# A change to a kernel

A Trainium2 kernel in raw Bass. Each change is traced through the code before it is run; then its result is given, and at the end why.

## The inputs

From the reference program:

~~~python
D_MODEL = 1024
BATCH = 1
SEQ = 256
DEPTH = 2
N_MIXERS = 2
N_META = 16
N_HEADS = 16
QK_NOPE_DIM = 64
QK_ROPE_DIM = 32
QK_HEAD_DIM = QK_NOPE_DIM + QK_ROPE_DIM
V_HEAD_DIM = 64
Q_LORA_RANK = 384
KV_LORA_RANK = 256
ROPE_THETA = 10000.0
Q_BLOCK = 128
POOL_WINDOWS = (2, 4, 8, 16)
N_POOL_GROUPS = len(POOL_WINDOWS)
POOL_GROUP_DIM = D_MODEL // N_POOL_GROUPS
D_FF = 2816
CONV_WIDTH = 3
NORM_EPS = 1e-6
N_MLA_LAYERS = len(range(0, DEPTH, N_MIXERS))
N_POOL_LAYERS = DEPTH - N_MLA_LAYERS
DEPTH_2 = 1
GLA_HEADS = 4
GLA_DK = 64
GLA_DV = 128
GLA_QK_DIM = GLA_HEADS * GLA_DK
GLA_V_DIM = GLA_HEADS * GLA_DV
GATE_RANK = 16
GATE_NORMALIZER = 16.0
CHUNK = 64
CONV_DIM = 512
IN_SPLITS = (GLA_QK_DIM, GLA_QK_DIM, GLA_V_DIM, GLA_V_DIM, GATE_RANK, CONV_DIM, CONV_DIM, CONV_DIM)
IN_DIM = sum(IN_SPLITS)
MIX_DIM = GLA_V_DIM + CONV_DIM
FFN_HIDDEN = int(math.ceil(8 * D_MODEL / 3 / 256) * 256)
PLE_DIM = 256
_drawn_inputs = setup_inputs
def setup_inputs(seed=0):
    out = dict(first_inputs(seed))
    for name, value in second_inputs(seed + 1).items():
        if name != "x":
            out[name + "_2"] = value
    return out
def setup_inputs(seed=0):
    import zlib
    import numpy as np
    out = dict(_drawn_inputs(seed))
    spreads = {}
    factors = {'ffn_conv_b': 4.541, 'b_gate_2': 7.221, 'gn_g_2': 7.096, 'ln2_g_2': 3.187, 'ln3_g_2': 8.0}
    for name, (base, spread) in spreads.items():
        noise = np.random.default_rng([zlib.crc32(name.encode()), seed]).standard_normal(out[name].shape)
        drawn = base * np.exp(spread * noise) if base else spread * noise
        out[name] = __import__('jax').numpy.asarray(drawn.astype(out[name].dtype))
    for name, factor in factors.items():
        out[name] = (out[name] * factor).astype(out[name].dtype)
    return out
~~~

## The kernel

This version passes the check below. Parts that the changes do not touch are left out, as marked.

~~~python
from contextlib import ExitStack
import numpy as np
import concourse.bass as bass
from concourse import mybir
F32 = mybir.dt.float32
F32R = mybir.dt.float32r
BF16 = mybir.dt.bfloat16
I32 = mybir.dt.int32
# ... lines 9 to 15 stand in the diff
DC = D // P
META, SEQ = 16, 256
T1 = META + SEQ
HISTORY = 2
FF = 2816
FC = FF // P
NH, NOPE, ROPE, VD = 16, 64, 32, 64
# ... lines 23 to 25 left out
QT = [(0, 96), (96, 96), (192, 80)]
# ... lines 27 to 32 left out
SCALE = float(NOPE + ROPE) ** -0.5
# ... lines 34 to 41 left out
SLOT = 24 * P
UV_BANKS = (6, 7, 4, 5, 6, 7)
UQN_BANKS = UK_BANKS = (5, 1, 2, 3, 4, 0, 5, 1)
UQR_BANKS = (2, 3, 4, 0)
UQN_PARTS = ((0, 1), (1, 3), (3, 5), (5, 8))
# ... lines 47 to 53 stand in the diff
def token_tiles(T):
    n = -(-T // P)
# ... lines 56 to 60 left out
SQUARES_IN_M = {"a0": T1, "f0": T1, "a1": T1, "f1": SEQ + HISTORY, "g": SEQ, "out": SEQ}
# ... lines 62 to 65 left out
    at = 0
# ... lines 67 to 89 left out
FIRST_UNIT, FIRST_BLOCK, UNITS, BLOCKS = {}, {}, [], []
for _name, _units, _tiles, _blocks, _eng in STREAM:
    FIRST_UNIT[_name], FIRST_BLOCK[_name] = len(UNITS), len(BLOCKS)
# ... lines 93 to 99 left out
        UNITS.append(dict(name=_name, u=_u, tiles=_tiles, first=len(BLOCKS) - _blocks, blocks=_blocks))
# ... lines 101 to 113 left out
    first = n
# ... lines 115 to 117 left out
def vector_cols(n):
    if not pool_share(n):
        return UNITS[n]["tiles"] * P
    return UNITS[n]["tiles"] * P // 3 if UNITS[n]["name"] == "uqn" else (3 * UNITS[n]["tiles"] // 4) * P
# ... lines 122 to 132 left out
    def step(self, name=None):
        self.n += 1
        if name is not None:
            self.marks[name] = (self.engine, self.n, self.label if self.i is not None else None)
        return self.sem, 1
    def now(self):
        return self.sem, self.n if self.i is None else self.i * self.stride + self.n
def program(nc, dram, marks, final):
    ctx = ExitStack()
    with ctx:
        def sb(name, shape, dt=F32, stack=None):
            return (stack or ctx).enter_context(nc.sbuf_tensor(name, shape, dt))
# ... lines 145 to 147 left out
        def done(name, i=None):
            engine, n, loop = marks.get(name, ("scalar", 1, None))
            stride = marks.get(("stride", engine, loop), 1)
            if final and name not in marks:
                raise KeyError(name)
            if isinstance(i, tuple):
                i, n = i[0], n - i[1] * stride
            return step_sems[engine], n if i is None else i * stride + n
        products = sem("products")
        high_parts, low_parts_v, low_parts_g = sem("high_parts"), sem("low_parts_v"), sem("low_parts_g")
        freed = {"v": sem("freed_v"), "a": sem("freed_a")}
        loaded = [sem("weights_loaded_0"), sem("weights_loaded_1")]
# ... lines 160 to 163 left out
        p_in = sem("p_in")
        p_weights_in = sem("p_weights_in")
# ... lines 166 to 168 left out
        raw = [sb(f"raw{s}", [P, SLOT]) for s in range(2)]
        wh = [sb(f"w_high{s}", [P, SLOT], F32R) for s in range(2)]
        wl = [sb(f"w_low{s}", [P, SLOT], F32R) for s in range(2)]
# ... lines 172 to 174 left out
        h = sb("h", [P, DC, T1])
        m = sb("m", [P, DC, T1])
        uh = sb("u_high", [P, DC, T1], F32R)
        ul = sb("u_low", [P, DC, T1], F32R)
        acc = sb("acc", [P, 1, 3 * P])
        sq = sb("sq", [P, 2, 3 * P])
        rows = sb("r_rows", [P, T1])
        nt = sb("norm_t", [P, 8])
        eps_w = sb("eps_weights", [P, P])
        over = sb("mean_weights", [P, len(MEAN_OF)])
# ... lines 185 to 190 left out
        cv = sb("conv_out", [P, 2, T1])
        xf = sb("x_full", [P, T1])
        p_products = sb("p_products", [P, DC, SEQ])
        mla = ExitStack()
        Q = sb("q_heads", [P, NH, T1], stack=mla)
# ... lines 196 to 198 left out
        xh = sb("x_high", [P, FC, T1], F32R)
        xl = sb("x_low", [P, FC, T1], F32R)
# ... lines 201 to 211 left out
        rc = sb("row_inv", [96, 3, 3], stack=att)
        Pp = sb("probs", [96, 3, 560], stack=att)
        mask_b = sb("causal_bf16", [96, 96], BF16, stack=att)
        ident_b = sb("ident_bf16", [96, 96], BF16, stack=att)
        PT = sb("probs_t", [96, 2, 528], stack=att)
        att.close()
        pl = ExitStack()
        pz = sb("pool_z", [P, 3, D], stack=pl)
# ... lines 220 to 225 stand in the diff
        suf = sb("gla_suf", [P, 512])
        eq = sb("gla_exp_pre", [P, 512])
# ... lines 228 to 236 left out
        bank = [ctx.enter_context(nc.psum_tensor(f"bank{b}", [P, 512], F32)) for b in range(8)]
# ... lines 238 to 242 left out
        def whole(n):
            return p_raw
        def pcol(name, j=0, n=1):
            return par[:, bass.ds(PCOLS[name] + j, n)]
# ... lines 247 to 253 stand in the diff
        def first_pieces():
            w = UNITS[0]["tiles"] * P // PIECES
            return [slice(p * w, (p + 1) * w) for p in range(PIECES)]
        @block.sync
        def _(sp):
            sp.dma_start(par[:, 0:DC], dram["par"][:, 0:DC]).then_inc(gains_in, 16)
            for p, cols in enumerate(first_pieces()):
                sp.dma_start(h[:, 2 * p:2 * p + 2, :], dram["h0"][:, 2 * p:2 * p + 2, :]).then_inc(h_in[p], 16)
                sp.dma_start(first_weights[:, cols], dram["w_dq"][0, :, cols])\
                    .then_inc(loaded[0] if p == PIECES - 1 else pieces_in[p], 16)
            sp.dma_start(ident[:, :], dram["ident"]).then_inc(ident_in, 16)
# ... lines 265 to 276 left out
            for name, units, tiles, _, _ in STREAM:
                n0, cols, src = FIRST_UNIT[name], tiles * P, dram["w_" + name]
# ... lines 279 to 308 left out
                else:
# ... lines 310 to 313 left out
                    with sp.Fori(0, (units - apart) // 2) as i:
                        for k in range(apart, apart + 2):
                            n = 2 * i + (n0 + k)
                            slot_free(n, pool_share(n0 + k - 2))
                            sp.dma_start(raw[(n0 + k) % 2][:, 0:cols], src[2 * i + k, :, :])\
                                .then_inc(loaded[(n0 + k) % 2], 16)
                if name == "down0":
                    sp.wait_ge(*done("att out 7 low"))
                    sp.dma_start(wm[:, :, :], dram["window_means"]).then_inc(tables_in, 16)
                    sp.dma_start(p_raw, dram["w_pproj"][0, :, :]).then_inc(p_weights_in, 16)
                    sp.wait_ge(*done(f"x full 0 {FC}"))
                    sp.dma_start(cv[:, :, 0:SEQ], dram["p_t"]).then_inc(p_in, 16)
                if name == "down1":
                    sp.wait_ge(*done("post1 sums"))
                    sp.dma_start(lmask[:, :, :], dram["lmask"]).then_inc(tables_in, 16)
                    for half in range(2):
                        sp.dma_start(wgu[64 * half:64 * half + 16, :], dram["wgu"]).then_inc(tables_in, 16)
            for c in range(0, DC - 2, 2):
                sp.wait_ge(*done(f"final {c + 1}"))
                sp.dma_start(dram["out"][:, c:c + 2, :], m[:, c:c + 2, 0:SEQ]).then_inc(out_written, 16)
            sp.wait_ge(*done(f"final {DC - 2}"))
            sp.dma_start(dram["out"][:, DC - 2, :], m[:, DC - 2, 0:SEQ]).then_inc(out_written, 16)
            sp.wait_ge(out_written, 16 * (DC // 2 + 1))
        def first_half(n):
            return vector_cols(n) // P // 2 * P
# ... lines 339 to 351 left out
        def _(pe):
            S = Steps("tensor", step_sems["tensor"], marks)
            def parts_ready(n, i=None):
                at = n + 1 if i is None else 2 * i + (n + 1)
                pe.wait_ge(high_parts, at)
                pe.wait_ge(low_parts_v, at)
                if pool_share(n):
                    pe.wait_ge(low_parts_g, at)
            def bank_free(b, i=None, stride=0):
                before = BLOCKS[b]["before"]
                if before is not None:
                    x = BLOCKS[before]
                    pe.wait_ge(freed[x["eng"]], x["freed"] if i is None else i * stride + x["freed"])
            def three(out, hi, lo, rhi, rlo, start, stop):
                nc.tensor.matmul(out, hi, rhi, start=start, stop=False)
                nc.tensor.matmul(out, hi, rlo, start=False, stop=False)
                return nc.tensor.matmul(out, lo, rhi, start=False, stop=stop)
            def weights(n, j):
                return wh[n % 2][:, j * P:(j + 1) * P], wl[n % 2][:, j * P:(j + 1) * P]
            def unit(n, T, xs, chunk_ready=None, middle=None, i=None, order=None, first_low=None, between={}):
# ... lines 372 to 379 left out
                for at, k in enumerate(order or range(kc)):
# ... lines 381 to 390 left out
                    if low_ready is not None:
                        for b in range(nb):
                            hi, lo = weights(n, k * nb + b)
# ... lines 394 to 396 left out
                    for b in range(nb):
                        hi, lo = weights(n, k * nb + b)
# ... lines 399 to 404 left out
            def whole_unit(n, T, h_ready):
                U = UNITS[n]
# ... lines 407 to 410 left out
                for k in range(kc):
                    h_ready(k)
                    for b in range(nb):
                        tile = slice((k * nb + b) * P, (k * nb + b + 1) * P)
                        last = nc.tensor.matmul(bank[BLOCKS[U["first"] + b]["bank"]][:, 0:T], whole(n)[:, tile], h[:, k, 0:T],
# ... lines 416 to 421 stand in the diff
                bank_free(b)
                for _ in range(times):
                    nc.tensor.matmul(bank[BLOCKS[b]["bank"]][:, 0:T1], whole(n)[:, 0:P], whole(n)[:, 0:T1], start=True, stop=True)
            def blocks_in_turn(n, T, operands, kc, first_low=None, first=0, middle=None, between={}):
                U = UNITS[n]
                if first_low is not None:
                    pe.wait_ge(*done(first_low))
                for b in range(U["blocks"]):
# ... lines 430 to 434 left out
                    for k in range(kc):
                        hi, lo = weights(n, k * U["blocks"] + b)
# ... lines 437 to 471 left out
            def norm_rows(name, outs, first=0, signal=None):
                pe.wait_ge(*done(f"{name} inverse"))
                w = norm_height(name)
                for c, out in enumerate(outs):
                    unit_rows = ident if name in BY_SQRT else row_ident
                    last = nc.tensor.matmul(out, ny[0:w, first + c:first + c + 1].to_broadcast([w, P]),
                                            unit_rows[0:w, 0:out.shape[1]], start=True, stop=True)
                last.then_inc(*S.step(signal or f"{name} rows"))
            def keep_busy(n, times):
                b, at = UNITS[n]["first"], first_half(n)
                parts_ready(n)
                bank_free(b)
                for _ in range(times):
                    nc.tensor.matmul(bank[BLOCKS[b]["bank"]][:, 0:T1], wh[n % 2][:, at:at + P], wh[n % 2][:, at:at + T1],
                                     start=True, stop=True)
# ... lines 487 to 489 left out
            def keep_busy_early(n):
                b = UNITS[n]["first"]
                bank_free(b)
                for _ in range(2):
                    nc.tensor.matmul(bank[BLOCKS[b]["bank"]][:, 0:P], ones[:, :], ones[:, :], start=True, stop=True)
            def token_rows(b, n, at=0):
                return [bank[b][:, at + t0:at + t0 + w] for t0, w in token_tiles(n)]
            def latent_rows(b, at=0):
                return [bank[b][:, at + t0:at + t0 + n] for t0, n in TILES]
            def u_ready(name):
                def wait(c):
                    i, k = (c // 2, c % 2) if name == "e" and c < DC - 2 else (None, c)
                    pe.wait_ge(*done(f"{name} u high {k}", i))
                    pe.wait_ge(*done(f"{name} u low {k}", i))
                return wait
            def high_then_low(name):
                return (lambda c: pe.wait_ge(*done(f"{name} u high {c}")),
# ... lines 507 to 521 stand in the diff
                    for k in range(2):
                        unit(n0 + 2 + k, T, us, i=i)
            def ffn_down(l, T):
# ... lines 525 to 532 left out
                with pe.Fori(0, (DC - 2 - ahead) // 2) as i:
                    for k in range(2):
                        unit(n0 + 2 + k, T, (xh, xl), i=i)
                if l < 2:
                    name, n = f"fpost{l}", -(-T // P)
# ... lines 538 to 546 stand in the diff
            pe.wait_ge(*done("constants"))
            n = FIRST_UNIT["dq"]
# ... lines 549 to 699 left out
            last_sums("post0", len(TILES))
            keep_busy_whole(FIRST_UNIT["up0"], 1)
            norm_rows("post0", token_rows(R_BANK, T1))
            keep_busy_whole(FIRST_UNIT["up0"], 2)
# ... lines 704 to 710 stand in the diff
            def pooled(c, tiles, low):
                half, at = c // 4, slice(c * 256, c * 256 + 256)
                for t in tiles:
                    t0, nt_ = QT[t]
# ... lines 715 to 728 left out
                    if c % 4 == 3:
                        last.then_inc(products, 1)
# ... lines 731 to 735 left out
            high_ready, low_ready = high_then_low("a1")
            for c in range(DC):
                tiles = range(len(QT) - c // 4)
                if c < DC // 2:
# ... lines 740 to 745 stand in the diff
                pooled(c, tiles, True)
            pe.wait_ge(*done(f"a1 acc {DC - 3}"))
            nc.tensor.matmul(bank[NORM_BANK][:, 0:len(QT)], eps_w[:, :], ones[:, 0:len(QT)], start=True, stop=False,
                             skip_group_check=True)
            tile_sums(None, acc[:, 0, :])
            for c in (DC - 2, DC - 1):
                pe.wait_ge(*done(f"a1 sq {c}"))
                last = tile_sums(c, m[:, c, :], c == DC - 1)
            last.then_inc(*S.step("a1 sums"))
# ... lines 755 to 758 left out
            for c in range(DC):
                g, z = c // 2, first + c // 4 * len(QT)
                for b in range(z, z + len(QT)) if c % 4 == 0 else ():
                    pe.wait_ge(freed[BLOCKS[b]["eng"]], BLOCKS[b]["freed"])
                b = first + 2 * len(QT) + c
                bank_free(b)
                for t, (t0, nt_) in enumerate(QT):
                    last = nc.tensor.matmul(bank[BLOCKS[b]["bank"]][:, t0:t0 + WIN_COLS[t]],
                                            pz[0:nt_, t, c * P:(c + 1) * P],
# ... lines 768 to 799 stand in the diff
            keep_busy(FIRST_UNIT["gin_a"], 11)
            def level(l):
                if l == DIAGONAL:
                    pe.wait_ge(freed["v"], BLOCKS[FIRST_BLOCK["gin_k"] + 1]["freed"])
# ... lines 804 to 906 left out
        def _(act):
            S = Steps("scalar", step_sems["scalar"], marks)
            def high(n, i=None, first=None, middle=None):
                cols, U = UNITS[n]["tiles"] * P, UNITS[n]
                at = 16 * (n // 2 + 1)
                act.wait_ge(loaded[n % 2], at if i is None else 16 * i + at)
                if n >= 2:
                    at = through(n - 2)
                    act.wait_ge(products, at if i is None else i * 2 * UNITS[n - 2]["blocks"] + at)
                split = first_half(n) if first else 0
                if first:
                    nc.scalar.activation(wh[n % 2][:, 0:split], raw[n % 2][:, 0:split], ACT.Copy).then_inc(*S.step(first))
                if middle:
                    middle()
                nc.scalar.activation(wh[n % 2][:, split:cols], raw[n % 2][:, split:cols], ACT.Copy).then_inc(high_parts, 1)
# ... lines 922 to 931 left out
            def square(name, c, src, T, sem_and_1, k=None, i=None):
                if name in SQUARES_IN_M:
                    nc.scalar.activation(m[:, c, 0:T], src, ACT.Square).then_inc(*sem_and_1)
                    return
                if i is not None and name != "e":
                    act.wait_ge(*done(f"{name} acc {k}", (i, 1)))
                elif i is not None:
                    pass
                elif c >= 2 and name in LOOPED:
                    act.wait_ge(*done(f"{name} acc {c % 2}", (DC - 4) // 2))
                elif c >= 2:
                    act.wait_ge(*done(f"{name} acc {c - 2}"))
                nc.scalar.activation(sq[:, (c if k is None else k) % 2, 0:T], src, ACT.Square).then_inc(*sem_and_1)
            def rms(name, n):
                act.wait_ge(*done(f"{name} sums"))
                w = norm_height(name)
                nc.scalar.activation(nt[0:w, 0:n], bank[NORM_BANK][0:w, 0:n], ACT.Sqrt).then_inc(*S.step(f"{name} rms"))
            def load_table(func):
                nc.scalar.activation(warm[:, :], ident[:, 0:1], func).then_inc(*S.step())
            def u_high(name, c, T, t0, gain, k=None, i=None):
                label = c if k is None else k
                if i is not None:
                    act.wait_ge(*done(f"{name} acc {k}", (i, 1)))
                nc.scalar.activation(uh[:, c, 0:T], h[:, c, t0:t0 + T], ACT.Copy, scale=pcol(gain, c))\
                    .then_inc(*S.step(f"{name} u high {label}"))
                square(name, c, h[:, c, t0:t0 + T], T, S.step(f"{name} sq {label}"), k, i)
# ... lines 958 to 1003 left out
            def ffn_down(l):
# ... lines 1005 to 1012 left out
                for c in range(DC - 2, DC):
# ... lines 1014 to 1023 stand in the diff
                act.wait_ge(products, through(n - 2))
                for c in range(DC // 2):
                    cs = slice(c * 256, (c + 1) * 256)
                    nc.scalar.activation(pool_weights[:, cs], raw[n % 2][:, cs], ACT.Copy, scale=pcol("mix_pre1", c))\
                        .then_inc(*S.step())
                nc.scalar.activation(wh[n % 2][:, at:2 * at], raw[n % 2][:, at:2 * at], ACT.Copy).then_inc(high_parts, 1)
# ... lines 1030 to 1043 left out
            cols = first_pieces()[PIECES - 1]
# ... lines 1045 to 1095 left out
            for s in range(NH + 4):
# ... lines 1097 to 1107 left out
                if s < NH:
                    act.wait_ge(*done(f"neg max {s}"))
                    X, Y = bank[s % 2], bank[2 + s % 2]
                    for t, src in enumerate((X[0:96, 0:96], X[0:96, 96:288], Y[0:80, 0:T1])):
                        nq, at, w = QT[t][1], (0, 96, 288)[t], src.shape[1]
                        step = S.step(f"exp {s}")
                        nc.scalar.activation(Pp[0:nq, s % 3, at:at + w], src, ACT.Exp, bias=nb[0:nq, s % 2, t:t + 1],
                                             scale=SCALE, accum_out=sm[0:nq, s % 3, t:t + 1]).then_inc(*step)
# ... lines 1116 to 1133 left out
            for c in range(DC):
                act.wait_ge(*done(f"f0 h {c}"))
                u_high("f0", c, T1, 0, "ffn_pre0")
# ... lines 1137 to 1156 stand in the diff
                b, nt_ = FIRST_BLOCK["pool"] + half * len(QT) + t, QT[t][1]
                block_done(b)
                nc.scalar.activation(pz[0:nt_, t, half * 512:(half + 1) * 512], bank[BLOCKS[b]["bank"]][0:nt_, :],
                                     ACT.Copy, scale=nr[0:nt_, t:t + 1]).then_inc(freed["a"], 1)
            n = FIRST_UNIT["pool"]
            for c in range(DC):
                b = FIRST_BLOCK["pool"] + 2 * len(QT) + c
                block_done(b)
                nc.scalar.activation(post1_square(c), bank[BLOCKS[b]["bank"]][:, 0:T1], ACT.Square,
# ... lines 1166 to 1181 stand in the diff
            for c in range(DC):
                act.wait_ge(*done(f"g h {c}"))
                u_high("g", c, T, META, "ln1")
# ... lines 1185 to 1300 left out
        def _(dve):
# ... lines 1302 to 1317 left out
            def u_low(name, c, T, t0, gain, k=None, i=None):
                label = c if k is None else k
                dve.wait_ge(*done(f"{name} u high {label}", i))
                nc.vector.scalar_tensor_tensor(ul[:, c, 0:T], h[:, c, t0:t0 + T], pcol(gain, c),
                                               uh[:, c, 0:T].bitcast(F32), ALU.mult, ALU.subtract)\
                    .then_inc(*S.step(f"{name} u low {label}"))
# ... lines 1324 to 1358 left out
            def tiles_of(T):
                return -(-T // P)
# ... lines 1361 to 1366 left out
                nc.vector.tensor_tensor(out, bank[BLOCKS[b]["bank"]][:, 0:T], rows[:, 0:T], ALU.mult)\
# ... lines 1368 to 1370 left out
            def add_post(name, nxt, gain, T, t0, unit):
                Tm = SEQ if name == "fpost1" else T1
                norm(name, tiles_of(Tm))
                dve.wait_ge(*done(f"{name} rows"))
                spare = 3 * (unit % 2) + 2
                normed = bank[NORM_BANK][:, 64:64 + Tm], bank[spare][:, 0:Tm]
                def scale(c):
                    nc.vector.tensor_tensor(normed[c % 2], m[:, c, 0:Tm], bank[R_BANK][:, 0:Tm], ALU.mult)\
                        .then_inc(*S.step(f"{name} normed {c}"))
                scale(0)
                for c in range(DC + 1):
                    if c == 1:
                        u_low(nxt, 0, T, t0, gain)
                    if c < DC:
                        dve.wait_ge(*done(f"{name} normed {c}"))
                        nc.vector.tensor_tensor(h[:, c, T1 - Tm:T1], h[:, c, T1 - Tm:T1], normed[c % 2], ALU.add)\
                            .then_inc(*S.step(f"{nxt} h {c}"))
                    if c + 1 < DC:
                        scale(c + 1)
                    if c > 1:
                        u_low(nxt, c - 1, T, t0, gain)
                half, cols, at = first_half(unit), vector_cols(unit), unit % 2
                dve.wait_ge(high_parts, unit + 1)
                def low_half(cs, signal):
                    nc.vector.tensor_tensor(wl[at][:, cs], raw[at][:, cs], wh[at][:, cs].bitcast(F32), ALU.subtract)\
                        .then_inc(*signal)
                low_half(slice(0, half), S.step(f"{nxt} next low"))
                low_half(slice(half, cols), (low_parts_v, 1))
            def ffn_up(l, T, conv, name, skip=0):
                n0, T_in = FIRST_UNIT[f"up{l}"], T + skip
                def first_in():
# ... lines 1402 to 1408 stand in the diff
                    low(n0 + 2, None, f"first high {l} 0")
                    keep_rows(name, T_in)
# ... lines 1411 to 1422 left out
                def turn(j, place, before):
                    k, i = place
# ... lines 1425 to 1431 stand in the diff
                        if before is not None:
                            x_full(place, before)
# ... lines 1434 to 1459 left out
            def ffn_down_lows(l):
# ... lines 1461 to 1463 left out
                        low(n0 + k + 2, i)
# ... lines 1465 to 1470 stand in the diff
                                        ALU.subtract).then_inc(low_parts_v, 1)
# ... lines 1472 to 1478 left out
            nc.vector.memset(sq[:, :, :], 0.0).then_inc(*S.step())
# ... lines 1480 to 1498 left out
            norm("a0", tiles_of(T1))
# ... lines 1500 to 1573 left out
                    nc.vector.tensor_tensor(m[:, 4 * hf + q4, :], bank[BLOCKS[b]["bank"]][:, 0:T1], rope[:, hf, :],
                                            ALU.mult).then_inc(*signal)
# ... lines 1576 to 1580 left out
                nc.vector.tensor_copy(V[0:nq, t, half * 512:(half + 1) * 512], bank[BLOCKS[b]["bank"]][0:nq, :])\
# ... lines 1582 to 1643 left out
            norm("post0", tiles_of(T1))
# ... lines 1645 to 1668 left out
            norm("f0", tiles_of(T1))
# ... lines 1670 to 1676 left out
            norm("fpost0", tiles_of(T1))
            dve.wait_ge(*done("fpost0 rows"))
            n = FIRST_UNIT["down0"] + DC + 1
            normed = bank[NORM_BANK][:, 64:64 + T1], bank[3 * (n % 2) + 2][:, 0:T1], xf[:, 0:T1]
# ... lines 1681 to 1685 left out
            def add_fpost0(c):
                dve.wait_ge(*done(f"fpost0 normed {c}"))
                nc.vector.tensor_tensor(h[:, c, :], h[:, c, :], normed[c % 3], ALU.add).then_inc(*S.step(f"a1 h {c}"))
# ... lines 1689 to 1691 left out
            for c in range(1, DC):
                if c + 1 < DC:
                    scale_fpost0(c + 1)
                add_fpost0(c)
# ... lines 1696 to 1711 stand in the diff
                b, nt_ = FIRST_BLOCK["pool"] + half * len(QT) + t, QT[t][1]
# ... lines 1713 to 1730 stand in the diff
            add_post("fpost1", "g", "ln1", T, META, FIRST_UNIT["down1"] + DC + 1)
            norm("g", tiles_of(T))
# ... lines 1733 to 1737 left out
                nc.vector.scalar_tensor_tensor(gq[:, pair * T:(pair + 1) * T], bank[BLOCKS[b + 1 + pair]["bank"]][:, 0:T],
                                               float(GDK) ** -0.5, rows[:, 0:T], ALU.mult, ALU.mult)\
# ... lines 1740 to 1875 left out
                nc.vector.tensor_tensor(h[:, c, META:T1], h[:, c, META:T1], bank[BLOCKS[b]["bank"]][:, 0:T], ALU.add)\
# ... lines 1877 to 1935 left out
        def _(pool):
            S = Steps("pool", step_sems["pool"], marks)
            def low(n, i=None):
# ... lines 1939 to 1941 left out
                pool.wait_ge(high_parts, n + 1 if i is None else 2 * i + (n + 1))
                nc.gpsimd.tensor_tensor(wl[n % 2][:, at], raw[n % 2][:, at], wh[n % 2][:, at].bitcast(F32),
                                        ALU.subtract).then_inc(low_parts_g, pool_counts(n))
            def clear(after, start=EPS_SHARE):
                pool.wait_ge(*done(f"{after} sums"))
                nc.gpsimd.memset(acc[:, 0, 0:T1], start).then_inc(*S.step())
# ... lines 1948 to 1954 stand in the diff
                x = m[:, c, 0:T] if name in SQUARES_IN_M else post1_square(c) if name == "post1" else sq[:, label % 2, 0:T]
                nc.gpsimd.tensor_tensor(acc[:, a, 0:T], acc[:, a, 0:T], x, ALU.add).then_inc(*step)
# ... lines 1957 to 1996 left out
            clear("f0")
            down(0, T1)
# ... lines 1999 to 2007 stand in the diff
            low(FIRST_UNIT["pool"] + 2)
            clear("post1")
# ... lines 2010 to 2069 left out
    cols = []
# ... lines 2071 to 2118 left out
        for i, (t0, n) in enumerate(TT):
# ... lines 2120 to 2126 left out
def kernel(**inputs):
# ... lines 2128 to 2131 left out
    for final in (False, True):
        nc = bacc.Bacc("TRN2", target_bir_lowering=False, num_devices=1)
        dram = {name: nc.dram_tensor(f"{name}_dram", a.shape, mybir.dt.from_np(a.dtype), kind="ExternalInput").ap()
                for name, a in arrays.items()}
        dram["out"] = nc.dram_tensor("out_dram", (P, DC, SEQ), F32, kind="ExternalOutput").ap()
# ... lines 2137 to 2140 left out
~~~

## The check

Each version is built for the chip and then run in the instruction-level simulator with its race detector on. The run must end, and the outputs must be finite and agree with the reference within bounds. A version can fail by a data race, a semaphore race, a deadlock, NaN or inf, wrong values, a read of memory that it has not written, or a refusal by the build. The simulator fills memory that was never written with NaN and refuses most reads of bytes that still belong to an earlier tile. The race detector takes semaphore waits and drains, with what follows from them, as order. Queue order serves between TensorE's matmuls and transposes, except in the row-tile case below; on another engine it does not order a compute instruction's write after an earlier compute instruction's read, whatever the distance. It also counts as data races, when nothing orders them, two engines on one PSUM bank and 32-partition quadrant, reads included; two matmuls from different row tiles of one tiling mode into one bank and quadrant; and two Pool instructions in which different Q7 cores both read or both write the same 16 partitions, the cores being counted from each operand's start partition. A wait on an engine's compute instruction covers its earlier compute instructions. Most reads of SBUF or PSUM bytes last written under another tensor's name are refused, padding included.

## Change 1, to the kernel above

~~~diff
--- before.py
+++ after.py
@@ -9,7 +9,7 @@
 ALU = mybir.AluOpType
 ACT = mybir.ActivationFunctionType
 AX = mybir.AxisListType.X
-BY_SQRT = ("a0", "cq", "ck", "a1", "post0", "f0", "fpost0", "post1", "fpost1", "out")
+BY_SQRT = ("a0", "cq", "ck", "a1", "post0", "f0", "fpost0", "post1", "f1", "fpost1", "out")
 LOOPED = ("e", "fpost0", "fpost1")
 P = 128
 D = 1024
@@ -47,7 +47,7 @@
 BANKS = {"uv": UV_BANKS, "uk": UK_BANKS, "uqn": UQN_BANKS, "uqr": UQR_BANKS}
 WO_BANKS = ((0, 2), (1, 3), (4, 5), (0, 2))
 NORM_BANK, R_BANK = 6, 7
-EMBEDDING_BANKS = (1, 2, 3, 4)
+EMBEDDING_BANKS = (1, 0, 2, 3)
 GUESS, GUESS_A, GUESS_B = 0x5F1FFFF9, 0.703952253, 2.38924456
 FACTOR = -GUESS_A * 3.0 / 8.0
 PIECES = DC // 2
@@ -220,6 +220,12 @@
         wm = sb("window_means", [P, 4, WIN], stack=pl)
         pool_sq = sb("pool_squares", [P, DC, T1], stack=pl)
         pl.close()
+        pp = ExitStack()
+        p_wh = sb("p_weights_high", [P, 2 * DC * P], F32R, stack=pp)
+        p_wl = sb("p_weights_low", [P, 2 * DC * P], F32R, stack=pp)
+        p_h = sb("p_high", [P, 2, SEQ], F32R, stack=pp)
+        p_l = sb("p_low", [P, 2, SEQ], F32R, stack=pp)
+        pp.close()
         gq = sb("gla_q", [P, 512])
         gk = sb("gla_k", [P, 512])
         pre = sb("gla_pre", [P, 512])
@@ -247,7 +253,7 @@
         flat = lambda t: t.rearrange("p a t -> p (a t)")
         pool_weights = flat(pool_sq[:, :, :])
         first_weights, first_u = flat(K[:, :, :]), Q[:, 0:DC, :]
-        p_raw, p_wh, p_wl = flat(p_products[:, :, :]), flat(xh[:, 10:18, :]), flat(xl[:, 10:18, :])
+        p_raw, f1_weights = flat(p_products[:, :, :]), flat(Q[:, 0:DC // 2, :])
         block = ctx.enter_context(nc.Block())
         def through(n):
             return UNITS[n]["first"] + UNITS[n]["blocks"]
@@ -416,6 +422,27 @@
                                                 start=k == 0, stop=k == kc - 1)
                         if k == kc - 1:
                             last.then_inc(products, 1)
+            def half_whole_unit(n, T, t0):
+                U, ready = UNITS[n], high_then_low("f1")
+                parts_ready(n)
+                for b in range(2):
+                    bank_free(U["first"] + b)
+                for k in range(DC):
+                    if k < DC // 2:
+                        pe.wait_ge(*done(f"f1 h {k}"))
+                    else:
+                        ready[0](k)
+                        ready[1](k)
+                    for b in range(2):
+                        out = bank[BLOCKS[U["first"] + b]["bank"]][:, 0:T]
+                        if k < DC // 2:
+                            tile = slice((k * 2 + b) * P, (k * 2 + b + 1) * P)
+                            nc.tensor.matmul(out, f1_weights[:, tile], h[:, k, t0:t0 + T], start=k == 0, stop=False)
+                            continue
+                        hi, lo = weights(n, k * 2 + b)
+                        last = three(out, hi, lo, uh[:, k, 0:T], ul[:, k, 0:T], False, k == DC - 1)
+                        if k == DC - 1:
+                            last.then_inc(products, 1)
             def keep_busy_whole(n, times):
                 b = UNITS[n]["first"]
                 parts_ready(n)
@@ -507,15 +534,34 @@
                         lambda c: pe.wait_ge(*done(f"{name} u low {c}")))
             def squares(a, n):
                 return [acc[:, a, t0:t0 + w] for t0, w in token_tiles(n)]
+            def p_block(b):
+                if b == 0:
+                    for k in range(2):
+                        pe.wait_ge(*done(f"p weights low {k}"))
+                        pe.wait_ge(*done(f"p low {k}"))
+                if b == 2:
+                    x = BLOCKS[FIRST_BLOCK["down0"] + DC - 1]
+                    pe.wait_ge(freed[x["eng"]], x["freed"])
+                if b in (4, 6):
+                    pe.wait_ge(freed["v"], BLOCKS[through(FIRST_UNIT["pool"]) - 5 + b // 2]["freed"])
+                at = b % 2 * SEQ
+                out = bank[EMBEDDING_BANKS[b // 2]][:, at:at + SEQ]
+                for k in range(2):
+                    tile = slice((k * DC + b) * P, (k * DC + b + 1) * P)
+                    last = three(out, p_wh[:, tile], p_wl[:, tile], p_h[:, k, :], p_l[:, k, :], k == 0, k == 1)
+                if b % 2 == 1:
+                    last.then_inc(*S.step(f"p block {b // 2}"))
             def ffn_up(l, T, sums_name):
                 n0 = FIRST_UNIT[f"up{l}"]
                 us = (uh, ul)
                 if l == 0:
                     whole_unit(n0, T, lambda k: pe.wait_ge(*done(f"f0 h {k}")))
+                elif l == 1:
+                    half_whole_unit(n0, T, META - HISTORY)
                 else:
                     unit(n0, T, us, high_then_low(sums_name))
                 norm_sums(sums_name, f"{sums_name} acc {DC - 2}", squares(0, T), True)
-                unit(n0 + 1, T, us, p_products_kept if l == 1 else u_ready("f0") if l == 0 else None, None if l == 2 else lambda: norm_rows(sums_name, token_rows(R_BANK, T)),
+                unit(n0 + 1, T, us, second_unit_ready if l == 1 else u_ready("f0") if l == 0 else None, None if l == 2 else lambda: norm_rows(sums_name, token_rows(R_BANK, T)),
                      first_low=f"{sums_name} next low",
                      between={DC - 2: lambda: norm_rows(sums_name, token_rows(R_BANK, T))} if l == 2 else {})
                 with pe.Fori(0, (FC - 2) // 2) as i:
@@ -538,9 +584,15 @@
                     unit(n0 + DC - 2, T, (xh, xl))
                     unit(n0 + DC - 1, T, (xh, xl), None,
                          lambda: norm_sums(name, (f"{name} acc 1", (DC - 4) // 2), squares(0, T), True, late=(DC - 2,)))
-                    keep_busy_early(n0 + DC)
+                    if l == 0:
+                        p_block(0)
+                    else:
+                        keep_busy_early(n0 + DC)
                     last_sums(name, n)
-                    keep_busy(n0 + DC, 4)
+                    if l == 0:
+                        p_block(1)
+                    else:
+                        keep_busy(n0 + DC, 4)
             pe.wait_ge(*done("ones"))
             for _ in range(9):
                 nc.tensor.matmul(bank[R_BANK][:, 0:P], ones[:, :], ones[:, :], start=True, stop=True)
@@ -704,7 +756,8 @@
             ffn_up(0, T1, "f0")
             ffn_down(0, T1)
             norm_rows("fpost0", token_rows(R_BANK, T1))
-            keep_busy(FIRST_UNIT["pool"], 6)
+            p_block(2)
+            p_block(3)
             n = FIRST_UNIT["pool"]
             first = UNITS[n]["first"]
             parts_ready(n)
@@ -740,6 +793,9 @@
                     pe.wait_ge(*done(f"a1 h {c}"))
                     pooled(c, tiles, False)
                     continue
+                if c == DC // 2:
+                    for i in range(2):
+                        pe.wait_ge(*done(f"p products {i}"))
                 high_ready(c)
                 pooled(c, tiles, False)
                 low_ready(c)
@@ -768,32 +824,17 @@
                                             wm[0:nt_, g, WIN_AT[t]:WIN_AT[t] + WIN_COLS[t]],
                                             start=t == 0, stop=t == len(QT) - 1, skip_group_check=True)
                 last.then_inc(products, 1)
-            def p_block(b):
-                if b == 0:
-                    pe.wait_ge(*done("p weights low 0"))
-                    pe.wait_ge(*done("p weights low 1"))
-                    for k in range(2):
-                        pe.wait_ge(*done(f"p low {k}"))
-                if b % 2 == 0:
-                    pe.wait_ge(freed["v"], BLOCKS[through(FIRST_UNIT["pool"]) - 4 + b // 2]["freed"])
-                at = b % 2 * SEQ
-                out = bank[EMBEDDING_BANKS[b // 2]][:, at:at + SEQ]
-                for k in range(2):
-                    tile = slice((k * DC + b) * P, (k * DC + b + 1) * P)
-                    last = three(out, p_wh[:, tile], p_wl[:, tile], xh[:, 8 + k, 0:SEQ], xl[:, 8 + k, 0:SEQ], k == 0, k == 1)
-                if b % 2 == 1:
-                    last.then_inc(*S.step(f"p block {b // 2}"))
-            p_block(0)
-            p_block(1)
+            p_block(4)
+            p_block(5)
             norm_sums("post1", f"post1 acc {DC - 3}", squares(0, T1), True, late=(DC - 2, DC - 1))
-            p_block(2)
+            p_block(6)
             norm_rows("post1", token_rows(R_BANK, T1))
-            for b in range(3, DC):
-                p_block(b)
-            pe.wait_ge(*done("p products 0"))
-            def p_products_kept(k):
+            p_block(7)
+            def second_unit_ready(k):
                 if k == 0:
                     pe.wait_ge(*done("p products 3"))
+                if k < DC // 2:
+                    u_ready("f1")(k)
             ffn_up(1, SEQ + HISTORY, "f1")
             ffn_down(1, SEQ)
             norm_rows("fpost1", token_rows(R_BANK, SEQ))
@@ -1014,10 +1055,28 @@
                     post(f"fpost{l}", c, n0 + c, b0 + c, f"ffn_post{l}")
                     if c == DC - 1:
                         rms(f"fpost{l}", 3 if l == 0 else 2)
-                    if l == 0 and c == DC - 2:
+                    if l > 0:
+                        high(n0 + c + 2)
+                    elif c == DC - 2:
+                        p_in_parts()
                         pool_weights_in()
-                    else:
-                        high(n0 + c + 2)
+            def p_in_parts():
+                act.wait_ge(p_weights_in, 16)
+                for half in range(2):
+                    cs = slice(half * DC * P, (half + 1) * DC * P)
+                    nc.scalar.activation(p_wh[:, cs], p_raw[:, cs], ACT.Copy).then_inc(*S.step(f"p weights high {half}"))
+                act.wait_ge(p_in, 16)
+                for k in range(2):
+                    nc.scalar.activation(p_h[:, k, :], cv[:, k, 0:SEQ], ACT.Copy).then_inc(*S.step(f"p high {k}"))
+            def f1_weights_in():
+                n, at = FIRST_UNIT["up1"], first_half(FIRST_UNIT["up1"])
+                act.wait_ge(loaded[n % 2], 16 * (n // 2 + 1))
+                act.wait_ge(products, through(n - 2))
+                for c in range(DC // 2):
+                    cs = slice(c * 2 * P, (c + 1) * 2 * P)
+                    nc.scalar.activation(f1_weights[:, cs], raw[n % 2][:, cs], ACT.Copy, scale=pcol("ffn_pre1", c))\
+                        .then_inc(*S.step())
+                nc.scalar.activation(wh[n % 2][:, at:2 * at], raw[n % 2][:, at:2 * at], ACT.Copy).then_inc(high_parts, 1)
             def pool_weights_in():
                 n, at = FIRST_UNIT["pool"], first_half(FIRST_UNIT["pool"])
                 act.wait_ge(loaded[n % 2], 16 * (n // 2 + 1))
@@ -1137,20 +1196,19 @@
             rms("f0", 3)
             ffn_up(0, T1, True)
             ffn_down(0)
+            def keep_p_products(i):
+                act.wait_ge(*done(f"p block {i}"))
+                nc.scalar.activation(flat(p_products[:, 2 * i:2 * i + 2, :]), bank[EMBEDDING_BANKS[i]][:, :], ACT.Copy)\
+                    .then_inc(*S.step(f"p products {i}"))
             for c in range(DC):
                 act.wait_ge(*done(f"a1 h {c}"))
                 if c < DC // 2:
                     square("a1", c, h[:, c, :], T1, S.step(f"a1 sq {c}"))
                 else:
                     u_high("a1", c, T1, 0, "mix_pre1")
-                if c in (4, 5):
-                    if c == 4:
-                        act.wait_ge(p_in, 16)
-                    nc.scalar.activation(xh[:, 4 + c, 0:SEQ], cv[:, c - 4, 0:SEQ], ACT.Copy).then_inc(*S.step(f"p high {c - 4}"))
-            act.wait_ge(p_weights_in, 16)
-            for half in range(2):
-                cs = slice(half * DC * P, (half + 1) * DC * P)
-                nc.scalar.activation(p_wh[:, cs], p_raw[:, cs], ACT.Copy).then_inc(*S.step(f"p weights high {half}"))
+                if c in (1, 2):
+                    keep_p_products(c - 1)
+            f1_weights_in()
             rms("a1", 3)
             act.wait_ge(*done("a1 1/rms"))
             for half, t in ((0, 0), (0, 2), (1, 1)):
@@ -1166,16 +1224,20 @@
                                      scale=pcol("pool_scale", c)).then_inc(*S.step(f"post1 sq {c}"))
             rms("post1", 3)
             high(n + 2)
-            def keep_p_products(i):
-                act.wait_ge(*done(f"p block {i}"))
-                nc.scalar.activation(flat(p_products[:, 2 * i:2 * i + 2, :]), bank[EMBEDDING_BANKS[i]][:, :], ACT.Copy)\
-                    .then_inc(*S.step(f"p products {i}"))
-            keep_p_products(0)
+            keep_p_products(2)
+            T_in, t0 = SEQ + HISTORY, META - HISTORY
             for c in range(DC):
                 act.wait_ge(*done(f"f1 h {c}"))
-                u_high("f1", c, SEQ + HISTORY, META - HISTORY, "ffn_pre1")
-                if c in (2, 4, 6):
-                    keep_p_products(c // 2)
+                if c < DC // 2:
+                    square("f1", c, h[:, c, t0:t0 + T_in], T_in, S.step(f"f1 sq {c}"))
+                else:
+                    u_high("f1", c, T_in, t0, "ffn_pre1")
+                if c == 2:
+                    keep_p_products(3)
+            for c in range(DC // 2):
+                nc.scalar.activation(uh[:, c, 0:T_in], h[:, c, t0:t0 + T_in], ACT.Copy, scale=pcol("ffn_pre1", c))\
+                    .then_inc(*S.step(f"f1 u high {c}"))
+            rms("f1", 3)
             ffn_up(1, SEQ, True, HISTORY)
             ffn_down(1)
             T = SEQ
@@ -1402,7 +1464,7 @@
                     b = UNITS[n0]["first"]
                     for hf in range(2):
                         scaled(ur[:, hf, 2:2 + T_in], b + hf, (freed["v"], 1), T_in)
-                if l == 0:
+                if l < 2:
                     low(n0 + 2, None, f"first high {l} 0", lambda: (keep_rows(name, T_in), first_in()))
                 else:
                     norm(name, tiles_of(T_in))
@@ -1425,7 +1487,7 @@
                     n = n0 + (j if i is None else 2 + int(k[1]))
                     b = UNITS[n]["first"]
                     dve.wait_ge(*S.now())
-                    if l > 0 or k != 0:
+                    if l > 1 or k != 0:
                         scaled(ur[:, 0, 2:2 + T_in], b, (freed["v"], 1), T_in, i, 4)
                         scaled(ur[:, 1, 2:2 + T_in], b + 1, (freed["v"], 1), T_in, i, 4)
                     if conv:
@@ -1465,6 +1527,15 @@
                 if l > 0:
                     low(n0 + DC)
                     return
+                for half in range(2):
+                    cs = slice(half * DC * P, (half + 1) * DC * P)
+                    dve.wait_ge(*done(f"p weights high {half}"))
+                    nc.vector.tensor_tensor(p_wl[:, cs], p_raw[:, cs], p_wh[:, cs].bitcast(F32), ALU.subtract)\
+                        .then_inc(*S.step(f"p weights low {half}"))
+                for k in range(2):
+                    dve.wait_ge(*done(f"p high {k}"))
+                    nc.vector.tensor_tensor(p_l[:, k, :], cv[:, k, 0:SEQ], p_h[:, k, :].bitcast(F32), ALU.subtract)\
+                        .then_inc(*S.step(f"p low {k}"))
                 n, at = n0 + DC, first_half(n0 + DC)
                 dve.wait_ge(high_parts, n + 1)
                 nc.vector.tensor_tensor(wl[n % 2][:, at:2 * at], raw[n % 2][:, at:2 * at], wh[n % 2][:, at:2 * at].bitcast(F32),
@@ -1696,16 +1767,6 @@
                 if c > DC // 2:
                     u_low("a1", c - 1, T1, 0, "mix_pre1")
             u_low("a1", DC - 1, T1, 0, "mix_pre1")
-            half, cols, at = first_half(n), vector_cols(n), n % 2
-            dve.wait_ge(high_parts, n + 1)
-            def next_low(cs, signal):
-                nc.vector.tensor_tensor(wl[at][:, cs], raw[at][:, cs], wh[at][:, cs].bitcast(F32), ALU.subtract)\
-                    .then_inc(*signal)
-            next_low(slice(0, half), S.step())
-            second_half = lambda: next_low(slice(half, cols), (low_parts_v, 1))
-            dve.wait_ge(*done("p weights high 0"))
-            nc.vector.tensor_tensor(p_wl[:, 0:DC * P], p_raw[:, 0:DC * P], p_wh[:, 0:DC * P].bitcast(F32), ALU.subtract)\
-                .then_inc(*S.step("p weights low 0"))
             norm("a1", len(QT))
             dve.wait_ge(*S.now())
             for half, t in ((0, 1), (1, 0), (1, 2)):
@@ -1713,18 +1774,49 @@
                 block_done(b)
                 nc.vector.tensor_scalar(pz[0:nt_, t, half * 512:(half + 1) * 512], bank[BLOCKS[b]["bank"]][0:nt_, :],
                                         nr[0:nt_, t:t + 1], None, ALU.mult).then_inc(freed["v"], 1)
-            for k in range(2):
-                dve.wait_ge(*done(f"p high {k}"))
-                nc.vector.tensor_tensor(xl[:, 8 + k, 0:SEQ], cv[:, k, 0:SEQ], xh[:, 8 + k, 0:SEQ].bitcast(F32),
-                                        ALU.subtract).then_inc(*S.step(f"p low {k}"))
             for c in range(DC):
                 b = FIRST_BLOCK["pool"] + 2 * len(QT) + c
                 dve.wait_ge(*done(f"post1 sq {c}"))
                 nc.vector.tensor_scalar(m[:, c, :], bank[BLOCKS[b]["bank"]][:, 0:T1], psg[:, c:c + 1], None, ALU.mult)\
                     .then_inc(freed["v"], 1)
-            second_half()
+            n = FIRST_UNIT["up1"]
+            at, half, cols = n % 2, first_half(n), vector_cols(n)
+            dve.wait_ge(high_parts, n + 1)
+            nc.vector.tensor_tensor(wl[at][:, half:cols], raw[at][:, half:cols], wh[at][:, half:cols].bitcast(F32), ALU.subtract)\
+                .then_inc(low_parts_v, 1)
             dve.wait_ge(freed["v"], BLOCKS[FIRST_BLOCK["pool"] + 2 * len(QT) + DC - 1]["freed"])
-            add_post("post1", "f1", "ffn_pre1", SEQ + HISTORY, META - HISTORY, FIRST_UNIT["pool"] + 2)
+            norm("post1", tiles_of(T1))
+            dve.wait_ge(*done("post1 rows"))
+            n = FIRST_UNIT["up1"] + 1
+            normed = bank[NORM_BANK][:, 64:64 + T1], bank[3 * (n % 2) + 2][:, 0:T1], xf[:, 0:T1]
+            T_in, t0 = SEQ + HISTORY, META - HISTORY
+            def scale_post1(c):
+                if c >= 3:
+                    dve.wait_ge(*done(f"f1 h {c - 3}"))
+                nc.vector.tensor_tensor(normed[c % 3], m[:, c, 0:T1], bank[R_BANK][:, 0:T1], ALU.mult)\
+                    .then_inc(*S.step(f"post1 normed {c}"))
+            def add_post1(c):
+                dve.wait_ge(*done(f"post1 normed {c}"))
+                nc.vector.tensor_tensor(h[:, c, :], h[:, c, :], normed[c % 3], ALU.add).then_inc(*S.step(f"f1 h {c}"))
+            scale_post1(0)
+            add_post1(0)
+            scale_post1(1)
+            for c in range(1, DC):
+                if c + 1 < DC:
+                    scale_post1(c + 1)
+                add_post1(c)
+                if c > DC // 2:
+                    u_low("f1", c - 1, T_in, t0, "ffn_pre1")
+            u_low("f1", DC - 1, T_in, t0, "ffn_pre1")
+            half, cols, at = first_half(n), vector_cols(n), n % 2
+            dve.wait_ge(high_parts, n + 1)
+            nc.vector.tensor_tensor(wl[at][:, 0:half], raw[at][:, 0:half], wh[at][:, 0:half].bitcast(F32), ALU.subtract)\
+                .then_inc(*S.step("f1 next low"))
+            for c in range(DC // 2):
+                u_low("f1", c, T_in, t0, "ffn_pre1")
+            norm("f1", tiles_of(T_in))
+            nc.vector.tensor_tensor(wl[at][:, half:cols], raw[at][:, half:cols], wh[at][:, half:cols].bitcast(F32), ALU.subtract)\
+                .then_inc(low_parts_v, 1)
             ffn_up(1, SEQ, True, "f1", HISTORY)
             ffn_down_lows(1)
             T = SEQ
@@ -1948,7 +2040,7 @@
             def add_square(name, c, T, ready, a=0, k=None):
                 label = c if k is None else k
                 pool.wait_ge(*ready)
-                if name in SQUARES_IN_M and name not in ("f0", "out") and (name != "a1" or c >= DC // 2):
+                if name in SQUARES_IN_M and name not in ("f0", "out") and (name not in ("a1", "f1") or c >= DC // 2):
                     pool.wait_ge(*done(f"{name} u low {c}"))
                 pool.wait_ge(*S.now())
                 step = S.step(f"{name} acc {label}")
@@ -1999,9 +2091,6 @@
             clear("fpost0", 0.0)
             for c in range(DC - 2):
                 add_square("a1", c, T1, done(f"a1 sq {c}"))
-            pool.wait_ge(*done("p weights high 1"))
-            nc.gpsimd.tensor_tensor(p_wl[:, DC * P:2 * DC * P], p_raw[:, DC * P:2 * DC * P],
-                                    p_wh[:, DC * P:2 * DC * P].bitcast(F32), ALU.subtract).then_inc(*S.step("p weights low 1"))
             clear("a1")
             for b in range(DC - 2):
                 add_square("post1", b, T1, done(f"post1 sq {b}"))
~~~

### Trace

1. The diff, hunk by hunk.
- `BY_SQRT` gains "f1". `EMBEDDING_BANKS` becomes (1, 0, 2, 3).
- New SBUF tensors `p_wh`, `p_wl`, `p_h`, `p_l` on stack `pp`, entered after `pl.close()` and closed before `gq`.
- `p_wh`/`p_wl` leave `xh`/`xl`. `f1_weights` views `Q[:, 0:4, :]`.
- PE: `half_whole_unit` for up1. `p_block` moves: blocks 0 and 1 in down0, 2 and 3 after the fpost0 rows, 4 to 7 after the pool windows.
- ACT: `p_in_parts`, `f1_weights_in`, an earlier `keep_p_products`, and squares of f1 taken from `h`.
- DVE: lows of p in `ffn_down_lows(0)`, half of the up1 lows, and `scale_post1`/`add_post1` in three buffers.
- Pool: the second p low goes, and the f1 squares lose a wait for c < 4.

2. Bank use. `EMBEDDING_BANKS[0]` = 1 and `[1]` = 0, each holding 2 × 256 = 512 fp32, one whole bank. Block 2 waits for the freed count of down0's block DC-1. Blocks 4 and 6 wait on `through(pool) - 5 + 2` = -3 and `- 5 + 3` = -2, two of the last pool blocks. The bank table of the pool unit is left out, so the match of bank to block cannot be checked from the print.

3. `f1_weights`. Its columns are 4·272 = 1088, and 4·2·128 = 1024 are needed. Does the write hit live data in `xh`, if those share bytes? `f1_weights_in` waits `products` at `through(n - 2)`. The old `high(n0 + c + 2)` with c = 7 gives up1 = down0 + 9, so n-2 is down0's last unit, and its matmuls have read `xh`. PE reads `f1_weights` only after `parts_ready(n)`, whose `high_parts` increment follows the four writes on ACT. The Trainium skill describes ScalarE's queue as strict FIFO, and the check lets a wait cover earlier instructions. That access closes.

4. high_parts order. Old: pool, then up1 in `ffn_down`, then `high(n + 2)`. New: `pool_weights_in`, `f1_weights_in`, `high(n + 2)`. Three increments in the same order, so the counts agree. `wh[at:2*at]` covers tiles 8 to 15 if up1 has no pool share, and `pool_share` is left out.

5. f1 normalization. For c < 4, PE multiplies raw `h` by gain-scaled weights, and for c ≥ 4 it uses `uh`/`ul` times the split weights. Both give the unnormalized product. For the second unit, `uh[0:4]` is written after the eight squares and `ul[0:4]` follows "f1 u high c". `u_ready("f1")` waits for both when k < 4. This closes.

6. `add_post1`. Buffers rotate by c % 3. `scale_post1(3)` waits "f1 h 0", c = 4 waits "f1 h 1" and c = 7 waits "f1 h 4". `xf` is the third buffer; fpost0 used it on the same engine, and the later waits cover that. `h[:, c, :]` now gets all 272 columns as before, because Tm = T1 for post1.

7. The new tensors' place. Question: which bytes do they take? The order is `att.close()`, `pl = ExitStack()`, `pz`, `wm`, `pool_sq`, `pl.close()`, `pp = ExitStack()`, `p_wh` and so on. The released context gives its space back, so `pp` starts where `pl` started. Relative to that start, in bytes per partition:
- `pz`: 3·1024·4 = 12288, at [0, 12288).
- `wm`: [P, 4, WIN] from 12288. WIN must span the three tiles' window columns, so roughly 272 or more; 4·272·4 = 4352 takes it to at least 16640.
- `pool_sq`: 8·272·4 = 8704 after that.
- `p_wh`: 16·128·4 = 8192, at [0, 8192). `p_wl`: [8192, 16384). `p_h`: [16384, 18432). `p_l`: [18432, 20480).
So `p_wh` lies on `pz`, `p_wl` on `pz` and `wm`, `p_h` on `wm` and perhaps `pool_sq`, and `p_l` perhaps mainly on `pool_sq`.

8. Are the lifetimes disjoint? `wm` is loaded in sync's `if name == "down0"` branch, after "att out 7 low": `sp.dma_start(wm[:, :, :], dram["window_means"]).then_inc(tables_in, 16)`. The p parts are made at the end of down0, and the windows read `wm` after the pool unit. Hence `wm` is live while `p_wl[:, 1024:2048]`, bytes [12288, 16384), is written by DVE.

9. Is that write ordered after the DMA? DVE waits `done("p weights high 1")`. ACT waited `p_weights_in` at 16, which counts another DMA. The Trainium skill states that a DMA's completion is not FIFO per issuing engine and that only its full semaphore count proves landing. `tables_in` is not waited for in `p_in_parts`, nor in the new DVE lines. No printed wait on `tables_in` orders the `wm` DMA before the write, so it may be a write-write race on the same bytes.

10. A second pair. ACT runs `p_in_parts()` and then `pool_weights_in()`, which writes `pool_weights[:, 0:256]`, the start of `pool_sq`, near byte 16640 to 17400 and on for 4096 bytes in four writes. DVE reads `p_h` and writes `p_l` after "p high k" only. Nothing makes ACT's pool weights wait for DVE, nor DVE's `p_l` write wait for them. If these accesses of two engines touch the same bytes, they are unordered too.

11. A third consequence. The pool z writes into `pz` come before `p_block(4)`. Tile (0·8 + 4) of `p_wh` sits at bytes 2048 to 2560, inside `pz[:, 0, 512:640]`. `p_block(4)` would therefore read bytes last written as `pool_z`, and the window matmuls would read `wm` bytes last written as `p_weights_low`. Both are refused reads, but later in time than steps 9 and 10.

12. Does another buffer layout save it? `pp` would need to lie outside `pl`. For stacks closed and opened in this order, only an allocator that does not reuse closed space does that, and then the `att`/`pl` stacks would have no purpose. Nothing printed separates them.

13. Forecast. The new tensors overlay live pool tensors. Met first are the unordered writes: `p_wl` over the `wm` DMA, and `p_h`/`p_l` against `pool_weights`. The refused reads of step 11 come after and are the near alternative. The forecast is a data race.

Verdict before the run: it fails with a data race (chance of passing: 12 in 100).

### Result

The version read memory that it had not written, or went out of bounds.

~~~text
RuntimeError: Attempt to read data for sbuf tensor window_means (id: 55) accessed memory that's potentially conflicting with
  - p_weights_low (line 144, 
~~~

## Trying a fix

Steps 7, 8 and 11 found the fault. The message, cut after `p_weights_low (line 144, `, names step 7's overlap: `window_means` bytes under `p_wl`. A repair must supply bytes dead until `p_block(7)`; the pool unit's half-empty `wh`/`wl` slot and `uh`/`ul` chunks 0 and 1 need no new space.

~~~diff
--- before.py
+++ after.py
@@ -221,10 +221,4 @@
         pool_sq = sb("pool_squares", [P, DC, T1], stack=pl)
         pl.close()
-        pp = ExitStack()
-        p_wh = sb("p_weights_high", [P, 2 * DC * P], F32R, stack=pp)
-        p_wl = sb("p_weights_low", [P, 2 * DC * P], F32R, stack=pp)
-        p_h = sb("p_high", [P, 2, SEQ], F32R, stack=pp)
-        p_l = sb("p_low", [P, 2, SEQ], F32R, stack=pp)
-        pp.close()
         gq = sb("gla_q", [P, 512])
         gk = sb("gla_k", [P, 512])
@@ -255,4 +249,10 @@
         first_weights, first_u = flat(K[:, :, :]), Q[:, 0:DC, :]
         p_raw, f1_weights = flat(p_products[:, :, :]), flat(Q[:, 0:DC // 2, :])
+        p_wh, p_wl = wh[FIRST_UNIT["pool"] % 2], wl[FIRST_UNIT["pool"] % 2]
+        p_h, p_l = uh[:, 0:2, 0:SEQ], ul[:, 0:2, 0:SEQ]
+        def p_at(k, b):
+            return (b // 4 * 16 + k * 4 + b % 4) * P
+        def p_parts(k):
+            return [(slice(p_at(k, b), p_at(k, b) + 4 * P), slice((k * DC + b) * P, (k * DC + b + 4) * P)) for b in (0, 4)]
         block = ctx.enter_context(nc.Block())
         def through(n):
@@ -548,5 +548,5 @@
                 out = bank[EMBEDDING_BANKS[b // 2]][:, at:at + SEQ]
                 for k in range(2):
-                    tile = slice((k * DC + b) * P, (k * DC + b + 1) * P)
+                    tile = slice(p_at(k, b), p_at(k, b) + P)
                     last = three(out, p_wh[:, tile], p_wl[:, tile], p_h[:, k, :], p_l[:, k, :], k == 0, k == 1)
                 if b % 2 == 1:
@@ -1063,7 +1063,8 @@
             def p_in_parts():
                 act.wait_ge(p_weights_in, 16)
+                act.wait_ge(products, through(FIRST_UNIT["pool"] - 2))
                 for half in range(2):
-                    cs = slice(half * DC * P, (half + 1) * DC * P)
-                    nc.scalar.activation(p_wh[:, cs], p_raw[:, cs], ACT.Copy).then_inc(*S.step(f"p weights high {half}"))
+                    for dst, src in p_parts(half):
+                        nc.scalar.activation(p_wh[:, dst], p_raw[:, src], ACT.Copy).then_inc(*S.step(f"p weights high {half}"))
                 act.wait_ge(p_in, 16)
                 for k in range(2):
@@ -1529,8 +1530,8 @@
                     return
                 for half in range(2):
-                    cs = slice(half * DC * P, (half + 1) * DC * P)
                     dve.wait_ge(*done(f"p weights high {half}"))
-                    nc.vector.tensor_tensor(p_wl[:, cs], p_raw[:, cs], p_wh[:, cs].bitcast(F32), ALU.subtract)\
-                        .then_inc(*S.step(f"p weights low {half}"))
+                    for dst, src in p_parts(half):
+                        nc.vector.tensor_tensor(p_wl[:, dst], p_raw[:, src], p_wh[:, dst].bitcast(F32), ALU.subtract)\
+                            .then_inc(*S.step(f"p weights low {half}"))
                 for k in range(2):
                     dve.wait_ge(*done(f"p high {k}"))
~~~

Nothing overlays `wm`, `pz` or `pool_sq` now. Blocks 0 to 3 take slot columns 0 to 1023, dead after `p block 1`, which ACT awaits before `high(n + 2)`; blocks 4 to 7 take 2048 to 3071, beyond the sixteen-tile up units. `uh`/`ul` are rewritten only after `p block 3`. Space does not grow. The risk is a left-out user of those columns, or a PSUM bank conflict that the first fault hid. Chance of passing: 72 in 100.

The patched version passed the check.

The run confirms that the new places serve every read; the patched version was not run on a chip. It cures the fault and keeps the whole change. The added `products` wait has the count of the one in `pool_weights_in`, but it comes earlier, because the parts now enter the slot that down0's unit `DC - 2` read. Four phrases need correcting. "dead until `p_block(7)`" is needed for `p_h`, `p_l` and the weights of blocks 4 to 7; the weights of blocks 0 to 3 are needed only until `p block 1`, and `high(n + 2)` may rewrite their columns after it. "half-empty" is too little: the parts take 16 of the slot's 24 tiles. "Nothing overlays": `gq` still follows `pl.close()`. "rewritten only after `p block 3`" holds for chunks 0 to 3; a1's `u_high` rewrites chunks 4 to 7 earlier. That the slot columns are idle rests partly on left-out lines.

## Why change 1 failed

The deciding rule is the check's: most reads of bytes last written under another tensor's name are refused, this matmul's among them. Before the change the weight parts lay in chunks 10 to 17 of `xh` and `xl`, clear of the pool tensors, and were made after down0.

A chip would be harmed: the windows would multiply by low weight parts.

The trace in hindsight. Step 11 named the very read: "the window matmuls would read `wm` bytes last written as `p_weights_low`". Step 13 then ranked "the unordered writes" first and forecast a data race, but the run reported the read. Step 9 got there from the absence of a printed `tables_in` wait, although other waits on that path are not printed. The bad read needs no race: even with the DMA fully ordered before the subtraction, `wm` is loaded once and overwritten before its use.

Step 10 misadds: the first pool weight write takes 1024 bytes, so from 16640 it ends at 17664, and that start, like step 7's placing of `p_h` and `p_l` on `pool_sq`, is a guess because WIN is not printed. The run stopped at the read, after the accesses of steps 9 and 10 had run, and it reported no race in either.

The patched version follows each part to its last read. Blocks 0 to 3 may use slot columns that `high(n + 2)` rewrites, because ACT has waited for `p block 1` by then; blocks 4 to 7 are read later and lie past those columns.

To carry over. When a new tensor stack reuses closed space, lay both stacks out in bytes and follow every tensor of both from its write to its last read. A table loaded once and overwritten before that read fails however its writes are ordered, so rank it above a race that rests on an unprinted wait.
